# A change to a kernel

A Trainium2 kernel in raw Bass. Each change is traced through the code before it is run; then its result is given, and at the end why.

## The inputs

From the reference program:

~~~python
D_MODEL = 1024
BATCH = 1
SEQ = 512
DEPTH = 1
RWKV_HEADS = 8
RWKV_HEAD = 64
RWKV_WIDTH = RWKV_HEADS * RWKV_HEAD
DECAY_LORA = 64
AAA_LORA = 64
GATE_LORA = 128
RWKV_COLS = 3 * RWKV_WIDTH + DECAY_LORA + AAA_LORA + GATE_LORA
RWKV_SPLITS = [RWKV_WIDTH, 2 * RWKV_WIDTH, 3 * RWKV_WIDTH,
               3 * RWKV_WIDTH + DECAY_LORA, 3 * RWKV_WIDTH + DECAY_LORA + AAA_LORA]
DECAY_SCALE = 0.606531
LN_X_EPS = 64e-5
ATT_HEADS = 8
ATT_HEAD = 64
ATT_WIDTH = ATT_HEADS * ATT_HEAD
ATT_COLS = 3 * ATT_WIDTH
MOBA_BLOCK = 256
MOBA_TOPK = 3
Q_BLOCK = 128
ROPE_THETA = 10000.0
GATE_COLS = 2 * D_MODEL
IN_COLS = RWKV_COLS + ATT_COLS + GATE_COLS
N_GROUPS = 4
EXPERTS_PER_GROUP = 8
N_EXPERTS = N_GROUPS * EXPERTS_PER_GROUP
EXPERT_TOPK = 2
D_EXPERT = D_MODEL // 2
NORM_EPS = 1e-6
NEG_INF = -1e30
kernel_name = 'hybrid_rwkv7_moba_hmoe'
~~~

The reference program's inputs, by name, type and shape:

~~~text
x: float32 [1, 512, 1024]
c: float32 [1, 1024]
w_ada: float32 [1, 1024, 6144]
b_ada: float32 [1, 6144]
ln1_g: float32 [1, 1024]
ln2_g: float32 [1, 1024]
w_in: float32 [1, 1024, 5376]
mu_shift: float32 [1, 1792]
w0: float32 [1, 512]
w_lora_up: float32 [1, 64, 512]
a0: float32 [1, 512]
a_lora_up: float32 [1, 64, 512]
g_lora_up: float32 [1, 128, 512]
k_k: float32 [1, 512]
k_a: float32 [1, 512]
r_k: float32 [1, 8, 64]
lnx_g: float32 [1, 512]
lnx_b: float32 [1, 512]
q_norm_g: float32 [1, 64]
k_norm_g: float32 [1, 64]
w_br_rwkv: float32 [1, 512, 1024]
w_br_moba: float32 [1, 512, 1024]
w_out: float32 [1, 1024, 1024]
w_rg: float32 [1, 1024, 4]
b_rg: float32 [1, 4]
w_re: float32 [1, 1024, 32]
b_re: float32 [1, 32]
w1: float32 [1, 32, 1024, 512]
w3: float32 [1, 32, 1024, 512]
w2: float32 [1, 32, 512, 1024]
~~~

## The kernel

This version passes the check below. Parts that the changes do not touch are left out, as marked.

~~~python
import numpy as np
import concourse.bass as bass
from concourse import mybir
from contextlib import ExitStack
P = 128
SEQ, D = 512, 1024
TT = SEQ // P
KT = D // P
HD = 64
HEADS = 8
W = HEADS * HD
CT = W // P
# ... lines 13 to 24 left out
def shape_constants():
# ... lines 26 to 34 left out
    for n, m in enumerate([1, 2, 4, 8, 16, 32]):
# ... lines 36 to 42 left out
    half = HD // 2
# ... lines 44 to 46 left out
    tiles = lambda a: a.reshape(TT, P, HD).transpose(1, 0, 2).reshape(P, TT * HD)
# ... lines 48 to 56 left out
    parts["centre"] = eye - same / HD
    at, cols = {}, 0
    for k, v in parts.items():
        at[k] = (cols, v.shape[1])
# ... lines 61 to 63 left out
VECS = [("mu_shift", 14)] + [(n, CT) for n in ("w0", "a0", "k_k", "k_a", "r_k", "lnx_g", "lnx_b")] + [("b_ada", 2 * KT), ("ln1_g", KT), ("c", KT)]
VEC_AT = {n: (sum(k for _, k in VECS[:i]), k) for i, (n, k) in enumerate(VECS)}
VEC_COLS = sum(k for _, k in VECS)
def hybrid_layer(nc, A, out):
# ... lines 68 to 71 left out
    with ctx:
# ... lines 73 to 84 left out
        mid_r = sbr("mid_r", [P, 2 * CT * SEQ + TT * 3 * W], f32r)
        tokm_r = sbr("tokm_r", [P, TT, CT, 4, P], f32r)
# ... lines 87 to 92 left out
        bank = [banks[i // 2][:, i % 2, :] for i in range(8)]
# ... lines 94 to 102 left out
        ahat = sb("ahat", [P, CT, SEQ])
        bhat = sb("bhat", [P, CT, SEQ])
        qkv = sb("qkv", [P, TT, 3 * W])
        tokm = sb("tokm", [P, TT, CT, 4, P])
# ... lines 107 to 114 left out
        shift1, scale1 = mod1[:, 0:KT], mod1[:, KT:2 * KT]
        one = small[:, 59:60]
        squares = qkv[:, :, 0:D]
        rstd_rows = bhat[:, 0, :]
        turn_bank = (1, 0, 2, 3, 4, 5, 6, 7)
        ADA_ORDER = [0, 2, 1, 3]
        ada_turn = ADA_ORDER.index
        def ada_rows_of(n):
            t, i = ((2, 2), (2, 3), (3, 2), (3, 1))[ada_turn(n)]
            return tokm[:, t, i, :, :].rearrange("p a b -> p (a b)")
        row_heads = small[:, 56:57]
        warm = hT[:, 0, 0:P]
        xp = [ring[:, 2, i, :] for i in range(8)]
        xs = [mod[:, i, :] for i in range(8)]
        lora_wa = tokm[:, 3, 3, :, :].rearrange("p a b -> p (a b)")
        decay_end = sb("decay_end", [P, CT, NCH])
        decay_end2 = sb("decay_end2", [P, TT, HEADS])
        flat = ring[:, :, :, :].rearrange("p s k n -> p (s k n)")
        def group_part(k, at, n, heads=4):
            return flat[:, 3072 * k + at:3072 * k + at + n].rearrange("p (h n) -> p h n", h=heads)
        NG = 4
        FORMS = [flat[:, 3072 * k:3072 * k + 1024].rearrange("p (f h n) -> p f h n", f=4, h=4) for k in range(NG)]
        INV, INVT = ([group_part(k, at, 256) for k in range(NG)] for at in (1024, 1280))
        PP, XX, WU, HH = ([group_part(k, at, n) for k in range(NG)] for at, n in ((1536, 256), (1792, 256), (2048, 512), (2560, 256)))
        GG, QQ = PP, INV
        HH_OF = [flat[:, 6144 * i:6144 * i + 6144].rearrange("p (g n) -> p g n", g=2)[:, :, 2560:2816] for i in range(2)]
        STATE = xs[0].rearrange("p (h n) -> p h n", h=HEADS)
        DECAYS = mod[:, 1:5, :].rearrange("p a n -> p (a n)").rearrange("p (s h n) -> p s h n", s=TT, h=HEADS)
        gqk = zr[:, 12, 0:2 * HD].rearrange("p (a d) -> p a d", a=2)
        ssq = zr[:, 12, 128:192]
# ... lines 145 to 151 stand in the diff
        rsum = zr[:, 13, 0:2 * P].rearrange("p (b n) -> p b n", b=2)
        NUNIT = HEADS // 2 * TT
        tile_of = lambda u: TT - 1 - u % TT
        ln2_bc = zr[:, 8:10, :].rearrange("p a n -> p (a n)")
        merged = zr
        msc = [zr[:, 12 + i, :] for i in range(2)]
        ada_buf = sb("ada_buf", [P, NADA, 512])
        y_squares = ada_buf[:, 1:5, :]
        gn_rows, gn_inverse, lora_g = ada_buf[:, 0, :], ada_buf[:, 1, :], ada_buf[:, 5, :]
        gates = [ada_buf[:, i, :] for i in (2, 3, 4, 2)]
        first.close()
        NSLOT = 3
        w_ring = keep("w_ring", [P, 5, KT * DE])
        picked = keep("picked", [P, 2, D])
        xT = keep("xT", [P, KT, 2 * SLOTS])
        w_ab = keep("w_ab", [P, KT * DE])
        w_qkv = keep("w_qkv", [P, KT * DE])
        silu_a, hid = (keep(n, [SLOTS, DE]) for n in ("silu_a", "hid"))
        hidT = keep("hidT", [P, 4, SLOTS])
        slot_rows = keep("slot_rows", [SLOTS, NPASS], i32)
        row_weight = keep("row_weight", [SLOTS, NPASS])
        now = keep("now", [P, 2], i32)
        passes = keep("passes", [1, 1 + MAXOV], i32)
        pair_slots = keep("pair_slots", [P, NEXP // 2], i32)
        keep("w_pad", [P, 600 + NPASS - NEXP // 2])
        w_tok = keep("w_tok", [P, 2, KT * DE])
        W1_IN = [w_ab[:, :], w_tok[:, 1, :], w_ring[:, 4, :]]
        W3_IN = [w_tok[:, 0, :], w_ring[:, 1, :], w_qkv[:, :]]
        W2_IN = [w_ring[:, 2, :], w_ring[:, 3, :], w_ring[:, 0, :]]
        w13_view = lambda flat: flat.rearrange("p (k n) -> p k n", k=KT)
        w2_view = lambda flat: flat.rearrange("p (k n) -> p k n", k=4)
# ... lines 183 to 191 left out
        h2T_high = [ap.rearrange("p (k n) -> p k n", k=4) for ap in (
            xT_flat[:, 0:512], xT_flat[:, 512:1024], rt[:, 1024:1536], qkv.rearrange("p t n -> p (t n)")[:, 4096:4608])]
# ... lines 194 to 234 left out
        br_a, br_v, br_mm = sem("br_a"), sem("br_v"), sem("br_mm")
# ... lines 236 to 241 left out
        pt_mm, pt_a, pv_mm, pv_out = sem("pt_mm"), sem("pt_a"), sem("pv_mm"), sem("pv_out")
# ... lines 243 to 277 left out
        gn_mm, gn_v, gn_a = sem("gn_mm"), sem("gn_v"), sem("gn_a")
        w_ada = A["w_ada"].rearrange("b p (k n) -> b p k n", k=KT)
        R0, R1, R2, T0, ZR, QF, MF = 0, 1, 2, 3, 5, 6, 7
        flat_of = {R0: ring[:, 0, :, :].rearrange("p k n -> p (k n)"), R1: ring[:, 1, :, :].rearrange("p k n -> p (k n)"),
                   R2: ring[:, 2, :, :].rearrange("p k n -> p (k n)"), T0: tokm[:, 0:2, :, :, :].rearrange("p t c a b -> p (t c a b)"),
                   ZR: zr[:, 0:KT, :].rearrange("p k n -> p (k n)"), QF: qkv[:, :, :].rearrange("p t n -> p (t n)"), MF: mod[:, :, :].rearrange("p a n -> p (a n)")}
        part_of = {R0: ring_r[:, 0, :, :].rearrange("p k n -> p (k n)"), R1: ring_r[:, 1, :, :].rearrange("p k n -> p (k n)"),
                   T0: tokm_r[:, 0:2, :, :].rearrange("p t c q n -> p (t c q n)"),
                   QF: mid_r[:, 2 * CT * SEQ:], MF: mod_r[:, :, :].rearrange("p a n -> p (a n)")}
# ... lines 287 to 291 left out
        NTH_OF = {(kind, n): sum(w == v for _, _, w in FIRST[:i]) + 1 for i, (kind, n, v) in enumerate(FIRST)}
        Z_N = [256] + [384] * 4
        MIX_AT = {("z", n): KT * sum(Z_N[:n]) for n in range(5)}
        MIX_AT.update({("att", n): KT * (sum(Z_N) + 256 * n) for n in range(6)})
        mix_n = lambda kind, n: Z_N[n] if kind == "z" else 256
        def land(eng, kind, n):
            eng.wait_ge(ring_in[BUF_OF[kind, n]], 16 * NTH_OF[kind, n])
        def first_view(kind, n):
            if kind == "ada":
                return flat_of[BUF_OF[kind, n]].rearrange("p (k n) -> p k n", k=KT)
            return flat_of[BUF_OF[kind, n]][:, 0:KT * mix_n(kind, n)].rearrange("p (k n) -> p k n", k=KT)
        def parts_view(kind, n):
            size, buf = KT * mix_n(kind, n), BUF_OF[kind, n]
            lo = part_of[buf][:, 0:size]
            hi = part_of[buf][:, 4096 - 2048:4096] if kind == "att" else part_of[MF][:, 0:size] if buf == R0 else part_of[T0][:, 0:size] if buf == R1 else part_of[QF][:, 3072:3072 + size]
            return tuple(f.rearrange("p (k n) -> p k n", k=KT) for f in (hi, lo))
        items = []
        blocks_of = lambda name, k: A[name].rearrange("b p (k n) -> b p k n", k=k)
        w_gate = blocks_of("w_gate", KT)
        N_BEFORE_MERGE = len(items)
        for b, name in enumerate(("w_br_rwkv", "w_br_moba")):
            items += [(blocks_of(name, CT)[0], mg_mm, KT * (b + 1))]
            items += [(w_gate[2 * b + j], mg_mm, KT * b + 4 * (j + 1)) for j in range(2)]
        items += [(blocks_of("w_out", KT)[j], out_mm, TT * (j + 1)) for j in range(2)]
        slot_of = [2, 4, 3, 0, 4, 1, 4, 0]
        nth_in_slot = [slot_of[:i].count(v) + 1 + sum(w == v for _, _, w in FIRST) for i, v in enumerate(slot_of)]
        last_in_slot = [max([j for j in range(i) if slot_of[j] == v], default=None) for i, v in enumerate(slot_of)]
        def slot_view(i, k=KT):
            return slot_flat(slot_of[i]).rearrange("p (k n) -> p k n", k=k)
        def slot_flat(v, ring=ring, tokm=tokm):
            return (ring[:, v, :, :].rearrange("p k n -> p (k n)") if v < NRING else
                    tokm[:, (0, 2)[v - NRING]:(2, 4)[v - NRING], :, :, :].rearrange("p t c a b -> p (t c a b)"))
# ... lines 324 to 333 stand in the diff
        Z_CUTS = 2 * 5 + KT + 2 * 6
        z_cut_count = lambda n: 2 * n + (0, 4, KT)[min(n, 2)]
        z_half_count = lambda n, half: ((0, 6), (5, 7))[n][half] if n < 2 else z_cut_count(n) + half
        h_cut_count = lambda k: k + (4 if k >= 4 else 1)
        att_cut_count = lambda n: z_cut_count(5) + 2 * n
        cut_count = lambda n: Z_CUTS + 2 * n + (KT if n == 5 else 0)
        def cut_views(i):
            return tuple(slot_flat(v, ring_r, tokm_r).rearrange("p (k n) -> p k n", k=KT) for v in (CUT[CUT_OF[i]][1], slot_of[i]))
        h_hi, h_lo = x_r[:, :, :], hT_r[:, :, :]
        m_hi, m_lo = hT_r[:, :, :], zr_r[:, 0:KT, :]
        qkv_r = mid_r[:, 2 * CT * SEQ:].rearrange("p (t n) -> p t n", t=TT)
        br_hi = qkv_r[:, :, 0:D]
        y_hi = (zr_r[:, 8:8 + CT, :], qkv_r[:, :, D:D + SEQ])
        y_lo = tuple(mid_r[:, CT * SEQ * b:CT * SEQ * (b + 1)].rearrange("p (k n) -> p k n", k=CT) for b in range(2))
        y_of = (ahat, bhat)
# ... lines 349 to 355 stand in the diff
        ADA_Q = (22, 38, 54, 64)
        block = ctx.enter_context(nc.Block())
        @block.sync
        def _(sp):
            for t in range(TT):
                sp.dma_start(x[:, t, :], A["x"][P * t:P * t + P, :]).then_inc(s_sum[t], 16)
            for kind, n, buf in FIRST:
                if (kind, n) in FREE_FOR:
                    sp.wait_ge(*FREE_FOR[kind, n])
                if kind == "ada":
                    src = w_ada[n]
                else:
                    src = A["w_mix"][:, MIX_AT[kind, n]:MIX_AT[kind, n] + KT * mix_n(kind, n)].rearrange("p (k n) -> p k n", k=KT)
                if (kind, n) == ("ada", 2):
                    sp.dma_start(first_view(kind, n)[:, 0:4, :], src[:, 0:4, :]).then_inc(ring_in[buf], 16)
                    sp.dma_start(first_view(kind, n)[:, 4:KT, :], src[:, 4:KT, :]).then_inc(s_ada2, 16)
                    continue
                sp.dma_start(first_view(kind, n), src).then_inc(ring_in[buf], 16)
                if (kind, n) == ("ada", 3):
                    sp.dma_start(lora_wa[0:64, :], A["w_lora_up"]).then_inc(s_lora_w, 16)
                    sp.dma_start(lora_wa[64:128, :], A["a_lora_up"]).then_inc(s_lora_w, 16)
            sp.wait_ge(att_mm, 12)
            sp.dma_start(lora_g, A["g_lora_up"]).then_inc(s_lora_w, 16)
            def ada_pieces(first, last):
                for q in range(first, last):
                    if q >= NADA:
                        sp.wait_ge(ada_used, q - NADA + 1)
                    n, k = 4 + q // KT, q % KT
                    sp.dma_start(ada_buf[:, q % NADA, :], w_ada[n, :, k, :]).then_inc(ada_ld[q % NADA], 16)
            for i, (src, _, _) in enumerate(items):
                before = last_in_slot[i]
# ... lines 387 to 390 left out
                if i == N_BEFORE_MERGE + 2:
                    sp.wait_ge(gn_done, CT)
# ... lines 393 to 396 left out
                    sp.wait_ge(pv_out, NUNIT)
# ... lines 398 to 405 left out
                dst = slot_view(i)[:, 0:k, 0:n] if n <= 512 else slot_view(i, k)
                sp.dma_start(dst, src).then_inc(ring_in[slot_of[i]], 16)
                if i in (2, 4, 5, 6):
                    at = (2, 4, 5, 6).index(i)
# ... lines 410 to 412 left out
            def load_half(dst, src, half, landed):
                part = slice(2048 * half, 2048 * half + 2048)
                sp.dma_start(dst[:, part], src[:, part]).then_inc(landed, 16)
            def load_w13_parts(e):
                c = e % NSLOT
                for q in range(4):
                    part = slice(1024 * q, 1024 * q + 1024)
# ... lines 420 to 441 left out
            for half, done in enumerate((TT + 3, 2 * TT + 1)):
# ... lines 443 to 457 left out
            for e in (LAST - 1, LAST):
                sp.wait_ge(w2_mm, e - NSLOT + 1)
                landed = w2_part[e - LAST + 1]
                for q in range(len(landed)):
                    part = slice(4096 // len(landed) * q, 4096 // len(landed) * (q + 1))
# ... lines 463 to 482 left out
        mm_at = lambda half, e: len(MM_EVENTS) * half + MM_EVENTS.index(e) + 1
        v_at = lambda half, e: len(V_EVENTS) * half + V_EVENTS.index(e) + 1
        a_at = lambda half, e: len(A_EVENTS) * half + A_EVENTS.index(e) + 1
# ... lines 486 to 493 left out
        def _(act):
# ... lines 495 to 510 left out
            def cut_first(kind, n, half):
                if half == 0:
                    land(act, kind, n)
                ks = slice(4 * half, 4 * half + 4)
# ... lines 515 to 542 left out
            def att_copy(g):
                h, t = g // 2, 2 * (g % 2)
                act.wait_ge(att_mm, g + 1)
                act.activation(qkv[:, t:t + 2, 256 * h:256 * h + 256], bank[4 + g % 3][:, :].rearrange("p (t n) -> p t n", t=2), ACT.Copy).then_inc(att_out, 1)
# ... lines 547 to 639 left out
            for half in range(2):
                for ev in A_EVENTS:
# ... lines 642 to 644 left out
                    for k in range(NG):
# ... lines 646 to 649 left out
                        elif ev == "wu":
                            src, dst = b_[:, :], WU[k]
                        elif ev == "h":
                            src, dst = b_[:, 0:256], HH[k]
                        elif ev == "m5":
# ... lines 655 to 661 left out
                for n in range(4):
                    at = 4 * half + n
                    act.wait_ge(out_y, at + 1)
                    act.activation(y_squares[:, :, CH * at:CH * at + CH], bank[2 * n + 1][:, 0:256].rearrange("p (c t) -> p c t", c=CT), ACT.Square)
                    act.activation(ahat[:, :, CH * at:CH * at + CH], bank[2 * n + 1][:, 0:256].rearrange("p (c t) -> p c t", c=CT), ACT.Copy).then_inc(out_a, 1)
            def turned_qk(i):
                j = QK_ORDER[i]
                act.wait_ge(qk_mm, i + 1)
                act.activation((qT, kT)[j // 4][:, j % 4, :], bank[QK_BANK[i]][:, :], ACT.Copy, scale=(1.0 if j // 4 else -HD ** -0.5)).then_inc(qk_a, 1)
            def gate_out(ct):
                act.wait_ge(gn_mm, GN_MM[f"gate{ct}"])
                if ct == 3:
                    act.wait_ge(gn_done, 1)
                act.activation(gates[ct], bank[GATE_BANK[ct]][:, :], ACT.Copy).then_inc(gn_a, 1)
            for i in range(3):
                turned_qk(i)
            act.wait_ge(gn_mm, GN_MM["squares"])
            act.activation(gn_rows, bank[3][:, :], ACT.Sqrt, bias=eps_x, scale=1.0 / HD).then_inc(gn_a, 1)
            turned_qk(3)
            act.activation(small[:, 57:58], one, ACT.Exp)
            def exps(u):
                i, at = tile_of(u), 8 * (u % 4)
                if u >= 3:
                    act.wait_ge(pt_mm, u - 2)
                act.wait_ge(max_v, u + 1)
                for odd in range(2):
                    act.activation(PROB[u % 3][:, odd, 0:P * (i + 1)], banks[u % 2][:, odd, 0:P * (i + 1)], ACT.Exp, bias=stat[:, at + odd:at + odd + 1],
                                   scale=-1.0, accum_out=stat[:, at + 4 + odd:at + 5 + odd]).then_inc(exp_a, 1)
            def turned_probs(u):
                n = P * (tile_of(u) + 1)
                act.wait_ge(pt_mm, u + 1)
# ... lines 693 to 706 stand in the diff
            def cut_branch_weights(b, q):
                if q == 0:
                    ring_wait(act, br_item(b))
                cut_branch(br_hi[:, :, quarter(q)], slot_view(br_item(b), CT)[:, :, quarter(q)])
            exps(0)
            gate_out(0)
            gate_out(1)
            exps(1)
            for u in range(NUNIT):
                turned_probs(u)
                if u + 2 < NUNIT:
                    exps(u + 2)
                if u in GATE_AT:
                    gate_out(GATE_AT[u])
# ... lines 721 to 728 stand in the diff
            for j in range(2 * KT):
                act.wait_ge(mg_mm, j + 1)
                if j >= 2:
                    act.wait_ge(mg_v, j - 1)
                act.activation(msc[j % 2], bank[2 + j % 2][:, :], ACT.Sigmoid).then_inc(mg_sig, 1)
                if j >= 4 and j % 2 == 0:
                    ada_copy(2 + j // 2)
                if j == 2:
                    act.wait_ge(pv_out, NUNIT)
                    for k in range(CT):
                        cut_branch(y_hi[1][:, k, :], bhat[:, k, :])
                if j == 5:
                    for q in range(2):
                        cut_branch_weights(1, q)
                if j == KT:
                    for q in range(2, 4):
                        cut_branch_weights(1, q)
                if j in CUT_AFTER:
                    cut_item(CUT_AFTER[j])
            ada_copy(10)
            ada_copy(11)
            for k in range(KT):
                act.wait_ge(mg_v, KT + k + 1)
                if k == 0:
                    act.wait_ge(mg_mm, 2 * KT)
                cut_hi(m_hi[:, k, :], merged[:, k, :])
            cut_item(5)
            def half_square(n, t):
                act.wait_ge(x2_done, TT * n + t + 1)
                if n or t:
# ... lines 759 to 824 left out
        def _(pool):
# ... lines 826 to 831 left out
            pool.wait_ge(prep_done, CT)
            pool.wait_ge(lora_mm, 2 * CT)
# ... lines 834 to 836 left out
            heads = lambda ap: ap.rearrange("p (h d) -> p h d", d=HD)
            for i in range(2 * TT):
                t, q = i // 2, heads(qkv[:, i // 2, W * (i % 2):W * (i % 2) + W])
                seq(pool.tensor_tensor(heads(turn_buf), q, q, ALU.mult))
                n = HD // 2
# ... lines 842 to 846 left out
            pool.tensor_scalar(ssq, ssq, 1.0 / HD, NORM_EPS, ALU.mult, ALU.add).then_inc(ssq_qk, 1)
            pool.wait_ge(rstd_qk, 1)
            pool.wait_ge(s_gqk, 32)
            for i in range(2 * TT):
                t, q = i // 2, heads(qkv[:, i // 2, W * (i % 2):W * (i % 2) + W])
                bc = lambda ap: ap.unsqueeze(1).to_broadcast([P, HEADS, ap.shape[1]])
                cos2, sin2 = (bc(const(n)[:, HD * t:HD * t + HD]) for n in ("cos2", "sin2"))
                seq(pool.tensor_tensor(q, q, ssq[:, 8 * i:8 * i + 8].unsqueeze(2).to_broadcast([P, HEADS, HD]), ALU.mult))
                seq(pool.tensor_tensor(q, q, bc(gqk[:, i % 2, :]), ALU.mult))
                half = HD // 2
                t1 = heads(turn_buf)
                pool.tensor_tensor(t1[:, :, 0:half], q[:, :, half:HD], sin2[:, :, 0:half], ALU.mult)
                seq(pool.tensor_tensor(t1[:, :, half:HD], q[:, :, 0:half], sin2[:, :, half:HD], ALU.mult))
# ... lines 860 to 862 left out
            for ct in range(CT):
# ... lines 864 to 867 left out
            for ct in range(CT):
                y_ = ahat[:, ct, :]
                pool.wait_ge(gn_v, 2 + ct + 1)
                pool.wait_ge(gn_a, 1 + ct + 1)
# ... lines 872 to 903 left out
        def _(dve):
# ... lines 905 to 929 left out
            halves = lambda ap: ap.rearrange("p (a b i) -> p a b i", a=2, b=2)
            def mod1_half(b):
                dve.wait_ge(ada_mm, ADA_COLS_AT[2 + b])
                seq(dve.tensor_tensor(halves(mod1)[:, :, b, :], halves(bank[0][:, 0:16])[:, :, b, :], halves(bias1)[:, :, b, :], ALU.add))
                c = slice(4 * b, 4 * b + 4)
# ... lines 935 to 946 left out
            def cut_first(kind, n, half):
                hi_, lo_ = parts_view(kind, n)
                ks = slice(4 * half, 4 * half + 4)
# ... lines 950 to 998 left out
            def hats(ct):
# ... lines 1000 to 1002 left out
                seq(dve.tensor_tensor(bhat[:, ct, :], xp[7], xp[3], ALU.mult))
# ... lines 1004 to 1007 left out
            def ended_forms(ct):
# ... lines 1009 to 1011 left out
                dve.tensor_tensor(chunks(xp[1]), chunks(bhat[:, ct, :]), end, ALU.mult)
# ... lines 1013 to 1060 left out
            def masked_forms(half, k):
                dve.wait_ge(solve_mm[k], mm_at(half, "ab"))
                for odd in range(2):
                    dst = FORMS[k][:, :, odd::2, :].rearrange("p (i f) h n -> p i (f h) n", i=2)
                    dve.tensor_tensor(dst, bank[2 * k + odd][:, :].rearrange("p (i f n) -> p i f n", i=2, f=4), causal, ALU.mult).then_inc(solve_v[k], 1)
                dve.wait_ge(solve_v[k], v_at(half, "mo"))
                dve.tensor_tensor(FORMS[k][:, 0], FORMS[k][:, 0], bc4("eye2"), ALU.add).then_inc(solve_v[k], 1)
            def chunk_decays():
                for half in range(2):
                    for c in range(2):
                        ins = dve.tensor_copy(decay_end2[HD * c:HD * c + HD, :, half::2],
                                              decay_end[HD * half:HD * half + HD, :, c::2].rearrange("p t s -> p s t"))
# ... lines 1073 to 1076 left out
            def next_state(half, n):
                at, to = 4 * half + n, slice(HD * (1 - n % 2), HD * (1 - n % 2) + HD)
# ... lines 1079 to 1088 left out
            def queries_added(half, k):
                a_, sc, g = bank[2 * k], 2 * half + k // 2, k % 2
                dve.wait_ge(solve_mm[k], mm_at(half, "q"))
                for c in range(2):
                    rows, toks = slice(HD * c, HD * c + HD), slice(P * sc + CH * c, P * sc + CH * c + CH)
                    for odd in range(2):
                        ins = dve.tensor_tensor(QQ[k][rows, odd::2, :], f4(a_[rows, 256:512])[:, odd::2, :],
                                                zr[HD * odd:HD * odd + HD, 2 * g:2 * g + 2, toks], ALU.add)
                ins.then_inc(solve_v[k], 1)
            for half in range(2):
                for ev in V_EVENTS[3:-1]:
                    for k in range(NG):
# ... lines 1101 to 1106 left out
                        elif ev == "m0":
                            dve.wait_ge(solve_v[k], v_at(half, "tt"))
                            ins = dve.tensor_tensor(INVT[k], FORMS[k][:, 0], bc4("level0_t"), ALU.mult)
                        elif ev[0] == "p":
                            ins = dve.tensor_tensor(PP[k], f4(b_[:, 0:256]), bc4("level" + ev[1]), ALU.mult)
                        elif ev == "g":
# ... lines 1113 to 1127 left out
                    masked_forms(1, 0)
                    next_state(0, 3)
                    for k in range(1, NG):
                        masked_forms(1, k)
                else:
                    queries_added(1, 0)
                    queries_added(1, 1)
                    next_state(1, 0)
                    queries_added(1, 2)
                    next_state(1, 1)
                    queries_added(1, 3)
                    next_state(1, 2)
            def norm_inverse(half):
                c = slice(256 * half, 256 * half + 256)
                dve.wait_ge(gn_a, 1)
                dve.reciprocal(gn_inverse[:, c], gn_rows[:, c]).then_inc(gn_v, 1)
            def normed(ct):
                dve.wait_ge(gn_mm, GN_MM[f"spread{ct}"])
                dve.scalar_tensor_tensor(ahat[:, ct, :], ahat[:, ct, :], col["lnx_g"][:, ct:ct + 1], bank[7][:, :], ALU.mult, ALU.mult).then_inc(gn_v, 1)
            def row_max(u):
                at = 8 * (u % 4)
                dve.wait_ge(s_mm, u + 1)
                dve.tensor_reduce(stat[:, at:at + 2], banks[u % 2][:, :, 0:P * (tile_of(u) + 1)], AX.X, ALU.min).then_inc(max_v, 1)
            def normalised(u):
                at, n = 8 * (u % 4), P * (tile_of(u) + 1)
                dve.wait_ge(exp_a, 2 * u + 2)
                seq(dve.reciprocal(stat[:, at + 6:at + 8], stat[:, at + 4:at + 6]))
                for odd in range(2):
                    prob = PROB[u % 3][:, odd, 0:n]
                    dve.tensor_scalar(prob, prob, stat[:, at + 6 + odd:at + 7 + odd], None, ALU.mult).then_inc(rsum_v, 1)
# ... lines 1158 to 1174 stand in the diff
            normalised(0)
            norm_inverse(1)
            for u in range(NUNIT):
                if u + 2 < NUNIT:
# ... lines 1179 to 1192 stand in the diff
                if q:
                    dve.wait_ge(ada_used, q)
                else:
                    dve.wait_ge(s_bias2, 16)
                dve.scalar_tensor_tensor(mod[:, n, :], ada_buf[:, q % NADA, :], small[:, 8 + k:9 + k], mod[:, n, :], ALU.mult, ALU.add).then_inc(ada_used, 1)
            for j in range(2 * KT):
                ct = j % KT
                for q in range(4 * j, 4 * j + 4):
                    ada_piece(q)
                dve.wait_ge(mg_sig, j + 1)
                if j < KT:
                    dve.tensor_tensor(merged[:, ct, :], msc[j % 2], bank[j % 2][:, :], ALU.mult).then_inc(mg_v, 1)
                else:
                    seq(dve.tensor_tensor(msc[j % 2], msc[j % 2], bank[j % 2][:, :], ALU.mult))
                    dve.tensor_tensor(merged[:, ct, :], merged[:, ct, :], msc[j % 2], ALU.add).then_inc(mg_v, 1)
                if j == 2:
                    for k in range(CT):
                        cut_branch(y_lo[1][:, k, :], bhat[:, k, :], y_hi[1][:, k, :], 4 + k + 1)
                if j == 5:
                    for q in range(2):
                        cut_branch_weights(1, q)
                if j == KT:
                    for q in range(2, 4):
                        cut_branch_weights(1, q)
                if j in CUT_AFTER:
                    cut_item(CUT_AFTER[j])
            for k in range(KT):
                cut_lo(m_lo[:, k, :], merged[:, k, :], m_hi[:, k, :], cut_count(4) + 2 + k + 1)
            cut_item(5)
            shift2, a2 = (mod[:, i:i + 2, :].rearrange("p a n -> p (a n)") for i in (2, 4))
# ... lines 1223 to 1226 left out
            out_sc = qkv.rearrange("p t n -> p (t n)")[:, 4096:6144].rearrange("p (i n) -> p i n", i=4)
            def residual(j):
# ... lines 1229 to 1232 left out
                elif j == 0:
# ... lines 1234 to 1237 left out
            def norm2(t):
# ... lines 1239 to 1242 left out
                for n in range(2):
                    c = slice(512 * n, 512 * n + 512)
                    dve.scalar_tensor_tensor(h2[:, t, c], h2[:, t, c], ln_stat[:, 12 + t:13 + t], shift2[:, c], ALU.mult, ALU.add).then_inc(h2_v, 1)
            def gained(n, t):
                c = slice(512 * n, 512 * n + 512)
# ... lines 1248 to 1383 left out
            def rows_cut(p):
                for n in range(2):
                    c = slice(512 * n, 512 * n + 512)
# ... lines 1387 to 1435 left out
        def _(pe):
# ... lines 1437 to 1481 left out
            def three_passes(dst, a, b, k, col_a, col_b, nk=KT):
                for n, (i, l) in enumerate(((0, 0), (0, 1), (1, 0))):
                    mm = pe.matmul(dst, a[i][:, k, col_a], b[l][:, k, col_b], start=(k == 0 and n == 0), stop=(k == nk - 1 and n == 2))
                return mm
            def z_part(j, ks):
                item = 0 if j < 2 else 1 + (j - 2) // 3
                at = P * (j if j < 2 else (j - 2) % 3)
                for k in ks:
                    if j == 0:
                        pe.wait_ge(cut_v, h_cut_count(k) + 1)
                    mm = three_passes(z_bank(j)[:, :], parts_view("z", item), (h_hi, h_lo), k, slice(at, at + P), slice(0, SEQ))
                return mm
            def lora(ct):
                for i, rows in enumerate((slice(0, 64), slice(64, 128))):
# ... lines 1496 to 1520 left out
            def att_unit(u):
# ... lines 1522 to 1531 left out
                for k in range(KT):
                    mm = three_passes(bank[4 + g % 3][:, at:at + 256], (h_hi, h_lo), w, k, slice(P * t, P * t + P), slice(0, 256))
# ... lines 1534 to 1589 left out
            pe.wait_ge(prep_done, CT)
            pe.wait_ge(turn_a, TT * CT)
# ... lines 1592 to 1594 left out
            def forms(half, k):
# ... lines 1596 to 1599 left out
                for j in range(2):
                    ct = 2 * (k % 2) + j
                    for f in range(4):
                        for odd, c in ((0, 0), (1, 1), (0, 1), (1, 0)):
                            rows, toks = slice(HD * odd, HD * odd + HD), slice(P * sc + CH * c, P * sc + CH * c + CH)
                            key = (bhat[rows, ct, toks], zr[rows, 4 + ct, toks])[f % 2]
                            query = (ahat[rows, ct, toks], zr[rows, ct, toks])[f // 2]
                            mm = pe.matmul(bank[2 * k + odd][CH * c:CH * c + CH, P * f + CH * j:P * f + CH * j + CH], key, query, start=True, stop=True)
                mm.then_inc(solve_mm[k], 1)
            def solve_step(half, k, ev):
                a_, b_ = bank[2 * k], bank[2 * k + 1]
                sc = 2 * half + k // 2
                for i in range(4):
                    ct, odd = head_of(k, i)
                    hc, at = slice(HD * odd, HD * odd + HD), slice(CH * i, CH * i + CH)
                    for c in range(2):
                        rows = slice(CH * c, CH * c + CH)
# ... lines 1617 to 1619 left out
                        w_, u_ = WU[k][rows, i, 0:HD], WU[k][rows, i, HD:P]
                        if ev == "t0":
                            mm = pe.matmul(a_[rows, at], tt_, const("eye2")[rows, :], start=True, stop=True)
                        elif ev == "x":
                            mm = pe.matmul(b_[rows, at], ak, V_, start=True, stop=True)
                        elif ev[0] == "p":
                            mm = pe.matmul(b_[rows, at], tt_, inv, start=True, stop=True)
                        elif ev[0] == "n":
                            mm = pe.matmul(a_[rows, at], invt, pp, start=True, stop=True)
                        elif ev == "m5":
                            mm = pe.matmul(a_[rows, 256 + CH * i:256 + CH * i + CH], pp, invt, start=True, stop=True)
                        elif ev == "wu":
                            pe.matmul(b_[rows, P * i:P * i + HD], invt, Ah, start=True, stop=True)
                        elif ev == "gh":
# ... lines 1634 to 1636 left out
                    for c in range(2):
                        rows, other = slice(CH * c, CH * c + CH), slice(CH * (1 - c), CH * (1 - c) + CH)
# ... lines 1639 to 1641 left out
                        elif ev == "wu":
                            mm = pe.matmul(b_[rows, P * i + HD:P * i + P], INVT[k][rows, i, :], XX[k][rows, i, :], start=True, stop=True)
                        elif ev == "gh":
                            mm = pe.matmul(b_[other, at], Bt, WU[k][rows, i, HD:P], start=True, stop=False)
                    if ev == "gh":
                        for c in range(2):
                            rows, other = slice(CH * c, CH * c + CH), slice(CH * (1 - c), CH * (1 - c) + CH)
                            mm = pe.matmul(b_[other, at], tokm[rows, sc, ct, 2, hc], tokm[rows, sc, ct, 0, hc], start=False, stop=True)
                mm.then_inc(solve_mm[k], 1)
            def chain(half, n):
                at, c = 4 * half + n, n % 2
                rows, to = slice(HD * c, HD * c + HD), slice(HD * (1 - c), HD * (1 - c) + HD)
                pe.wait_ge(solve_v[n], v_at(half, "q"))
                pe.wait_ge(chain_v, at)
                for k in (2 * (n // 2), 2 * (n // 2) + 1):
                    pe.wait_ge(solve_v[k], v_at(half, "g"))
                    for i in range(4):
                        h = 4 * (k % 2) + i
                        mm = pe.matmul(bank[2 * n][to, HD * h:HD * h + HD], GG[k][rows, i, :], STATE[rows, h, :], start=True, stop=True)
                mm.then_inc(chain_mm, 1)
            def outputs(half, n):
                at, rows = 4 * half + n, slice(CH * (n % 2), CH * (n % 2) + CH)
# ... lines 1664 to 1666 left out
                for k in (2 * (n // 2), 2 * (n // 2) + 1):
                    if at:
                        pe.wait_ge(solve_v[k], v_at(half, "q"))
                    for j in range(2):
                        ct = 2 * (k % 2) + j
                        dst = [bank[2 * n + 1][HD * odd:HD * odd + HD, CH * ct:CH * ct + CH] for odd in range(2)]
                        for odd in range(2):
                            i = 2 * j + odd
                            pe.matmul(dst[odd], WU[k][rows, i, HD:P], FORMS[k][rows, 2, i, :], start=True, stop=False)
                        for odd in range(2):
                            i = 2 * j + odd
                            mm = pe.matmul(dst[odd], tokm[rows, sc, ct, 0, HD * odd:HD * odd + HD], FORMS[k][rows, 3, i, :], start=False, stop=(at == 0))
                        if at:
                            for odd in range(2):
                                i = 2 * j + odd
                                mm = pe.matmul(dst[odd], STATE[rows, 2 * ct + odd, :], QQ[k][rows, i, :], start=False, stop=True)
# ... lines 1683 to 1690 left out
            for half in range(2):
                for ev in MM_EVENTS[1:]:
                    for k in range(NG):
# ... lines 1694 to 1697 left out
                        elif ev == "p1":
                            pe.wait_ge(solve_v[k], v_at(half, "n0"))
                            pe.wait_ge(solve_a[k], a_at(half, "x"))
                        elif ev[0] == "p":
                            pe.wait_ge(solve_a[k], a_at(half, f"nm{int(ev[1]) - 1}"))
                        elif ev == "nm1":
                            pe.wait_ge(solve_v[k], v_at(half, "m0"))
                            pe.wait_ge(solve_v[k], v_at(half, "p1"))
                        elif ev[0] in "nm":
                            pe.wait_ge(solve_v[k], v_at(half, "p" + ev[-1]))
                        elif ev == "wu":
                            pe.wait_ge(solve_a[k], a_at(half, "m5"))
                        elif ev == "gh":
# ... lines 1711 to 1731 left out
            def turn_qk(i):
                j = QK_ORDER[i]
                c0 = W * (j // 4) + P * (j % 4)
                for t in range(TT):
                    if i < 2:
                        pe.wait_ge(rope_done, 2 * t + 1 + j // 4)
                    mm = pe.transpose(bank[QK_BANK[i]][:, P * t:P * t + P], qkv[:, t, c0:c0 + P], ident)
                mm.then_inc(qk_mm, 1)
            def output_gate(ct):
                pe.matmul(bank[GATE_BANK[ct]][:, :], lora_g[:, P * ct:P * ct + P], zr[:, 13, :], start=True, stop=True).then_inc(gn_mm, 1)
            def spread_inverse(ct):
                rows = slice(HD * (ct // 2), HD * (ct // 2) + HD)
                for h in range(2):
                    c = 32 * ct + 16 * h
                    mm = pe.matmul(bank[7][HD * h:HD * h + HD, :], ident[rows, c:c + 1].to_broadcast([HD, HD]), gn_inverse[rows, :], start=True, stop=True)
                mm.then_inc(gn_mm, 1)
            turn_qk(0)
            turn_qk(1)
            pe.wait_ge(out_a, NCH - 1)
            turn_qk(2)
            pe.wait_ge(out_a, NCH)
            for ct in range(CT):
                mm = pe.matmul(bank[3][32 * ct:32 * ct + 32, :], const("head_ones")[:, 48:80], y_squares[:, ct, :], start=True, stop=True)
            mm.then_inc(gn_mm, 1)
            turn_qk(3)
            def scores(u):
                p, i = u // TT, tile_of(u)
                pe.wait_ge(qk_a, 2 * (p + 1))
                if u >= 2:
                    pe.wait_ge(exp_a, 2 * (u - 1))
                n, own = P * i, slice(P * i, P * i + P)
                rows = [slice(HD * odd, HD * odd + HD) for odd in range(2)]
                for odd in range(2):
                    pe.matmul(banks[u % 2][:, odd, own], ident_bf, mask_bf, start=True, stop=False)
                for odd in range(2):
                    mm = pe.matmul(banks[u % 2][:, odd, own], qT[rows[odd], p, own], kT[rows[odd], p, own], start=False, stop=True)
                if i:
                    for odd in range(2):
                        mm = pe.matmul(banks[u % 2][:, odd, 0:n], qT[rows[odd], p, own], kT[rows[odd], p, 0:n], start=True, stop=True)
                mm.then_inc(s_mm, 1)
            def turn_probs(u):
                pe.wait_ge(rsum_v, 2 * u + 2)
                if u:
                    pe.wait_ge(pt_a, u)
                for odd in range(2):
                    for kt in range(tile_of(u) + 1):
                        mm = pe.transpose(banks[2][:, odd, P * kt:P * kt + P], PROB[u % 3][:, odd, P * kt:P * kt + P], ident)
                mm.then_inc(pt_mm, 1)
# ... lines 1780 to 1791 stand in the diff
            scores(1)
            pe.wait_ge(s_lora_w, 48)
            output_gate(0)
            pe.wait_ge(qk_a, 3)
            output_gate(1)
            pe.wait_ge(gn_a, 3)
            for u in range(NUNIT):
                if u + 2 < NUNIT:
                    scores(u + 2)
                turn_probs(u)
                if u:
                    weighted(u - 1)
                if u == 0:
                    pe.wait_ge(qk_a, 4)
                    output_gate(2)
                elif u == 1:
                    pe.wait_ge(gn_a, 4)
                    pe.wait_ge(gn_v, 2)
                    spread_inverse(0)
                elif u == 2:
                    pe.wait_ge(gn_v, 3)
                    spread_inverse(1)
                elif u == 3:
                    pe.wait_ge(gn_v, 4)
                    turn_qk(4)
                elif u == 4:
                    pe.wait_ge(qk_a, 5)
# ... lines 1819 to 1841 stand in the diff
                    pe.wait_ge(gn_done, CT)
                for k in range(CT):
                    mm = three_passes(bank[j % 2][:, :], (br_hi, br_lo(b)), (y_hi[b], y_lo[b]), k, slice(P * ct, P * ct + P), slice(0, SEQ), nk=CT)
                if j == KT - 1:
                    mm.then_inc(br_mm, 1)
            def gate(j):
                b, ct = j // KT, j % KT
                i = N_BEFORE_MERGE + 3 * b + 1 + ct // 4
                pe.wait_ge(cut_v, cut_count(CUT_OF[i]) + 2)
                for k in range(KT):
                    mm = three_passes(bank[2 + j % 2][:, :], cut_views(i), (h_hi, h_lo), k,
                                      slice(P * (ct % 4), P * (ct % 4) + P), slice(0, SEQ))
                mm.then_inc(mg_mm, 1)
            def ada_rows(n):
                pe.wait_ge(ada_used, KT * (n - 3))
                if n >= 8:
                    pe.wait_ge(ada_out, n - 7)
                pe.matmul(bank[4 + n % 4][:, :], one.to_broadcast([P, P]), mod[:, n - 4, :], start=True, stop=True).then_inc(ada_mm, 1)
            for b in range(2):
                project(KT * b)
                project(KT * b + 1)
                for ct in range(KT):
                    if ct >= 2:
                        project(KT * b + ct)
                    gate(KT * b + ct)
                    if ct % 2 and KT * b + ct > 1:
                        ada_rows(3 + (KT * b + ct) // 2)
            ada_rows(11)
            pe.wait_ge(pv_out, NUNIT)
            def turn_h2(t):
                for n in range(2):
# ... lines 1873 to 1889 left out
            def out_part(n, t, ks):
                for k in ks:
                    if n == 0 and t == 0:
                        pe.wait_ge(cut_v, cut_count(4) + 2 + k + 1)
                    mm = three_passes(bank[4 + t][:, :], (m_hi, m_lo), cut_views(len(items) - 2 + n), k, slice(P * t, P * t + P), slice(0, 512))
# ... lines 1895 to 1992 left out
            def first_products(e):
# ... lines 1994 to 1997 left out
                elif e not in IN_PARTS or e == NSLOT:
# ... lines 1999 to 2072 left out
def kernel(**inputs):
# ... lines 2074 to 2088 left out
    blocks = [w_in[:, 3 * W:RW_COLS]] + [_np.concatenate([w_in[:, W * a + P * ct:W * a + P * ct + P] for a in (1, 0, 2)], 1) for ct in range(CT)]
# ... lines 2090 to 2103 left out
~~~

## The check

Each version is built for the chip and then run in the instruction-level simulator with its race detector on. The run must end, and the outputs must be finite and agree with the reference within bounds. A version can fail by a data race, a semaphore race, a deadlock, NaN or inf, wrong values, a read of memory that it has not written, or a refusal by the build. The simulator fills memory that was never written with NaN and refuses most reads of bytes that still belong to an earlier tile.

## Change 1, to the kernel above

~~~diff
--- before.py
+++ after.py
@@ -145,7 +145,7 @@
         rms_qk = zr[:, 12, 192:256]
         stat = zr[:, 12, 256:320]
         qT, kT = (tokm[:, i, :, :, :].rearrange("p c a b -> p c (a b)") for i in range(2))
-        PROB = [flat[:, at:at + 1024].rearrange("p (o n) -> p o n", o=2) for at in (4096, 5120, 0)]
+        PROB = [flat[:, at:at + 1024].rearrange("p (o n) -> p o n", o=2) for at in (4096, 5120, 3072)]
         PROBT = [flat[:, 6144 + 1024 * b:7168 + 1024 * b].rearrange("p (o n) -> p o n", o=2) for b in range(2)]
         pair_masks = zr[:, 12, 320:448].bitcast(bf16)
         ident_bf, mask_bf = pair_masks[:, 0:P], pair_masks[:, P:2 * P]
@@ -324,10 +324,13 @@
         CUT = [(N_BEFORE_MERGE + i, slot, free) for i, slot, free in ((1, 0, 0), (2, 1, 0), (4, 2, KT), (5, 3, KT), (6, 2, KT + 4), (7, 1, 2 * KT))]
         QK_ORDER = (0, 4, 1, 5, 2, 6, 3, 7)
         QK_BANK = (4, 6, 5, 7, 7, 7, 7, 7)
-        QK_AT = {3: 4, 4: 5, 5: 6, 6: 7}
+        QK_AT = {3: 4, 4: 5, 7: 6, 8: 7}
+        BR_ORDER = (0, 2, 1, 3)
         GATE_BANK = (4, 5, 7, 7)
-        GATE_AT = {0: 2, 7: 3}
-        SPREAD_GN_AT = {1: 0, 2: 1, 8: 2, 9: 3}
+        Y_TWO = 11
+        y_bank = lambda u: bank[7] if u >= Y_TWO and u % 2 else bank[6]
+        GATE_AT = {0: 2, 5: 3}
+        SPREAD_GN_AT = {1: 0, 2: 1, 6: 2, 9: 3}
         GN_MM = {"squares": 1, "gate0": 2, "gate1": 3, "gate2": 4, "spread0": 5, "spread1": 6, "gate3": 7, "spread2": 8, "spread3": 9}
         CUT_OF = {c[0]: n for n, c in enumerate(CUT)}
         CUT_AFTER = {0: 1, KT - 2: 2, KT + 1: 3, KT + 5: 4}
@@ -349,7 +352,8 @@
         br_item = lambda b: N_BEFORE_MERGE + 3 * b
         br_lo = lambda b: ring_r[:, slot_of[br_item(b)], :, :].rearrange("p k n -> p (k n)").rearrange("p (k n) -> p k n", k=CT)
         quarter = lambda q: slice(256 * q, 256 * q + 256)
-        BR_CUT_AT = (10, 11, 12, 13)
+        BR_CUT_AT = (6, 8, 9, 10)
+        GATE_CUT_AT = 12
         Z_TILES = [12, 13] + [4 * a + ct for ct in range(CT) for a in (1, 0, 2)]
         z_bank = lambda j: bank[(4, 5, 6, 7, 3)[j] if j < 5 else 4 + (j - 5) % 3]
         ADA_LD_AT = [0] * (NADA // 2) + [sum(w == v for _, _, w in FIRST) for v in (ZR, QF, MF)]
@@ -693,14 +697,14 @@
                 if u >= 2:
                     act.wait_ge(pv_mm, u - 1)
                 act.activation(PROBT[u % 2][:, :, 0:n], banks[2][:, :, 0:n], ACT.Copy).then_inc(pt_a, 1)
-            def cut_item(n):
+            def cut_item(n, halves=(slice(0, 4), slice(4, 8))):
                 i, _, free = CUT[n]
                 ring_wait(act, i)
                 if n == 2:
                     act.wait_ge(br_mm, 1)
                 elif free:
                     act.wait_ge(mg_mm, free)
-                for half in (slice(0, 4), slice(4, 8)):
+                for half in halves:
                     cut_hi(cut_views(i)[0][:, half, :], slot_view(i)[:, half, :])
             def cut_branch(dst, src):
                 act.activation(dst, src, ACT.Copy).then_inc(br_a, 1)
@@ -721,8 +725,10 @@
                 if u in QK_AT:
                     turned_qk(QK_AT[u])
                 if u in BR_CUT_AT:
-                    cut_branch_weights(0, BR_CUT_AT.index(u))
-            cut_item(0)
+                    cut_branch_weights(0, BR_ORDER[BR_CUT_AT.index(u)])
+                if u == GATE_CUT_AT:
+                    cut_item(0, (slice(0, 4),))
+            cut_item(0, (slice(4, 8),))
             def ada_copy(n):
                 act.wait_ge(ada_mm, n + 5)
                 act.activation(mod[:, n - 4, :], bank[4 + n % 4][:, :], ACT.Copy).then_inc(ada_out, 1)
@@ -1158,17 +1164,18 @@
             def y_att(u):
                 p, i = u // TT, tile_of(u)
                 dve.wait_ge(pv_mm, u + 1)
-                dve.tensor_copy(bhat[:, p, P * i:P * i + P], bank[6][:, 0:P]).then_inc(pv_out, 1)
-            def cut_item(n):
+                dve.tensor_copy(bhat[:, p, P * i:P * i + P], y_bank(u)[:, 0:P]).then_inc(pv_out, 1)
+            def cut_item(n, halves=(0, 1)):
                 i = CUT[n][0]
-                for a, half in enumerate((slice(0, 4), slice(4, 8))):
+                for a in halves:
+                    half = slice(4 * a, 4 * a + 4)
                     cut_lo(cut_views(i)[1][:, half, :], slot_view(i)[:, half, :], cut_views(i)[0][:, half, :], cut_count(n) + a + 1)
             def cut_branch(dst, src, hi_, n):
                 dve.wait_ge(br_a, n)
                 dve.tensor_tensor(dst, src, hi_.bitcast(f32), ALU.subtract).then_inc(br_v, 1)
             def cut_branch_weights(b, q):
                 c = quarter(q)
-                cut_branch(br_lo(b)[:, :, c], slot_view(br_item(b), CT)[:, :, c], br_hi[:, :, c], 8 * b + q + 1)
+                cut_branch(br_lo(b)[:, :, c], slot_view(br_item(b), CT)[:, :, c], br_hi[:, :, c], 8 * b + (q if b else BR_ORDER.index(q)) + 1)
             row_max(0)
             norm_inverse(0)
             row_max(1)
@@ -1179,14 +1186,16 @@
                     row_max(u + 2)
                 if u + 1 < NUNIT:
                     normalised(u + 1)
-                if u - 1 in BR_CUT_AT:
-                    cut_branch_weights(0, BR_CUT_AT.index(u - 1))
                 if u:
                     y_att(u - 1)
+                if u - 1 in BR_CUT_AT:
+                    cut_branch_weights(0, BR_ORDER[BR_CUT_AT.index(u - 1)])
+                if u - 1 == GATE_CUT_AT:
+                    cut_item(0, (0,))
                 if u in SPREAD_GN_AT:
                     normed(SPREAD_GN_AT[u])
             y_att(NUNIT - 1)
-            cut_item(0)
+            cut_item(0, (1,))
             def ada_piece(q):
                 n, k = q // KT, q % KT
                 dve.wait_ge(ada_ld[q % NADA], 16 * (ADA_LD_AT[q % NADA] + q // NADA + 1))
@@ -1780,12 +1789,14 @@
             def weighted(u):
                 p, i = u // TT, tile_of(u)
                 pe.wait_ge(pt_a, u + 1)
+                if u == Y_TWO:
+                    pe.wait_ge(gn_v, 2 + CT)
                 if u:
-                    pe.wait_ge(pv_out, u)
+                    pe.wait_ge(pv_out, u if u < Y_TWO else u - 1)
                 for kt in range(i + 1):
                     for odd in range(2):
                         v = 2 * W + HD * (2 * p + odd)
-                        mm = pe.matmul(bank[6][HD * odd:HD * odd + HD, 0:P], qkv[:, kt, v:v + HD], PROBT[u % 2][:, odd, P * kt:P * kt + P], start=(kt == 0), stop=(kt == i))
+                        mm = pe.matmul(y_bank(u)[HD * odd:HD * odd + HD, 0:P], qkv[:, kt, v:v + HD], PROBT[u % 2][:, odd, P * kt:P * kt + P], start=(kt == 0), stop=(kt == i))
                 mm.then_inc(pv_mm, 1)
             scores(0)
             pe.wait_ge(gn_a, 1)
@@ -1819,23 +1830,23 @@
                     turn_qk(5)
                 elif u == 5:
                     pe.wait_ge(qk_a, 6)
+                    output_gate(3)
+                elif u == 6:
+                    pe.wait_ge(gn_a, 5)
+                    spread_inverse(2)
+                elif u == 7:
+                    pe.wait_ge(gn_v, 5)
                     turn_qk(6)
-                elif u == 6:
+                elif u == 8:
                     pe.wait_ge(qk_a, 7)
                     turn_qk(7)
-                elif u == 7:
+                elif u == 9:
                     pe.wait_ge(qk_a, 8)
-                    output_gate(3)
-                elif u == 8:
-                    pe.wait_ge(gn_a, 5)
-                    spread_inverse(2)
-                elif u == 9:
-                    pe.wait_ge(gn_v, 5)
                     spread_inverse(3)
             weighted(NUNIT - 1)
             def project(j):
                 b, ct = j // KT, j % KT
-                pe.wait_ge(br_v, 8 * b + ct // 2 + 1)
+                pe.wait_ge(br_v, 8 * b + (ct // 2 if b else BR_ORDER.index(ct // 2)) + 1)
                 if j >= 2:
                     pe.wait_ge(mg_v, j - 1)
                 if j == 0:
~~~

### Trace

1. The hunks, in order.
 - `PROB[2]` moves from ring offset 0 to 3072.
 - `QK_AT`, `GATE_AT` and `SPREAD_GN_AT` are retimed. `BR_ORDER`, `Y_TWO = 11` and `y_bank` are new.
 - `BR_CUT_AT` becomes (6, 8, 9, 10), and `GATE_CUT_AT = 12` is new.
 - ACT: `cut_item` takes halves. The branch quarters go in `BR_ORDER`, and half of item 1 is cut at u = 12.
 - DVE: `y_att` reads `y_bank(u)`. `cut_item` takes halves, the `br_a` count goes through `BR_ORDER`, and `y_att` precedes the cuts.
 - PE: `weighted` writes bank 6 or bank 7 with new waits. The bank 7 jobs at u = 5 to 9 are reordered, and `project` gets a new `br_v` count.

2. Place of `PROB[2]`. A slot is KT*512 = 4096 elements, so it now holds 3072 to 4095, the end of slot 0. `PROB[0]` starts at 4096, so there is no overlap. Which older data lay there? `FORMS[1]`, at 3072 to 4095, which PE's `outputs` read. The first write is `exps(2)`, which ACT issues after `turned_probs(0)` with its `act.wait_ge(pt_mm, 1)`. The Trainium skill's tensor engine page says matmuls complete in program order, so `pt_mm` 1 covers every earlier `outputs`. DVE's writes of FORMS fed those matmuls. Later reuse at u = 5, 8, 11, 14 keeps `pt_mm, u - 2`, which is the transposes of u-3. Closed.

3. The early half of gate item 1. `CUT[0]` is item 1, high part in slot 0, low part in place in slot 4 (`slot_of[1]` = 4, tokm tiles 2 and 3). `slice(0, 4)` of `k` is elements 0 to 2047 of slot 0. At u = 12 the live PROB buffers are 3072 to 6143 and PROBT 6144 to 8191, so no live byte is hit; the old offset 0 would have been. Group 0's solver data at 0 to 2047 was last read before `pt_mm`, as in step 2.
 The second half, 2048 to 4095, does cover `PROB[2]`. It is written after the loop, when ACT has passed `act.wait_ge(pt_mm, 16)`; `PROB[2]`'s last unit is 14, whose transposes are `pt_mm` 15. DVE's `normalised(14)` came before those through `rsum_v`. Ordered.

4. Counts of that cut. ACT makes half 0 first and half 1 second, with no other printed cut between, so the counts remain `cut_count(0) + 1` and `+ 2`. DVE passes a = 0 at its u = 13 and a = 1 after the loop: the same numbers, the same order. `gate(0)` waits `cut_count(CUT_OF[i]) + 2`, both halves. Does DVE block ACT? ACT's u = 12 needs `exps(14)`, so `max_v` 15, made by DVE at u = 12. DVE then waits at u = 13 for the ACT cut. No cycle.
 Item 1's landing rests on SP. SP's waits for items 0 and 1 are in left-out lines; the printed waits are `gn_done, CT` at item 2 and a `pv_out, NUNIT` whose item is not visible. Nothing printed ties item 1 to the end of attention.

5. Branch quarters against the transposes. `br_hi` overlies qkv columns 0 to 1023. `turn_qk(i)` reads 128 columns: i = 0..7 gives j = 0, 4, 1, 5, 2, 6, 3, 7. Quarter 0 (j 0, 1) needs i = 0, 2; quarter 2 (j 4, 5) needs i = 1, 3; quarter 1 (j 2, 3) needs i = 4, 6; quarter 3 (j 6, 7) needs i = 5, 7. ACT writes quarter 0 at u = 6 and quarter 2 at u = 8, after `turned_qk(0..3)`, each of which waited `qk_mm, i + 1`. Quarter 1 goes at u = 9, after `turned_qk(6)` at u = 7; quarter 3 at u = 10, after `turned_qk(7)` at u = 8. All readers are done. `weighted` reads columns from 2*W = 1024 on, untouched.

6. Branch counts. `br_a` goes 1 to 4 in the order 0, 2, 1, 3; DVE waits 1, 2, 3, 4 by `BR_ORDER.index(q)`. `project(0)` waits 1; ct = 2 uses quarter 1 and waits 2+1 = 3; ct = 4 uses quarter 2 and waits 2; ct = 6 waits 4. The second branch keeps 8*1 + q + 1, after four more for `y_lo[1]`. The counts agree.

7. Bank 7 through the units. u = 3: `gn_v` 4, then `turn_qk(4)`. u = 4: `qk_a` 5, then `turn_qk(5)`. u = 5: `qk_a` 6 (ACT's `turned_qk(5)` at u = 4), then `output_gate(3)`. u = 6: `gn_a` 5, which is rows 1, gates 2 to 4, then `gate_out(3)` at ACT u = 5; `spread_inverse(2)` follows. u = 7: `gn_v` 5, two inverses plus `normed(0..2)`, the last at DVE u = 6; then `turn_qk(6)`. u = 8: `qk_a` 7, `turn_qk(7)`. u = 9: `qk_a` 8, `spread_inverse(3)`. Each writer waits for the preceding reader. `GN_MM` order: gate3 is 7, spread2 is 8, spread3 is 9, as issued.
 `gate_out(3)` waits `gn_done, 1`; Pool's ct 0 needs `gn_v` 3 and `gn_a` 2, both met by u = 1.

8. Are the q and k rows ready for scores? `scores(8)` at PE u = 6 needs `qk_a` 6, from ACT u = 4. `scores(12)` at PE u = 10 needs `qk_a` 8, from ACT u = 8, whose transposes PE issued at u = 8. Neither waits on later PE work.

9. Two y banks. Units 11, 13, 15 use bank 7; the rest use bank 6. `weighted(11)`, at PE u = 12, waits `gn_v` 6: `normed(3)`, DVE u = 9, has finished with bank 7. Its `pv_out` 10 is looser, but `y_att(10)` reads bank 6, another bank. `weighted(12)` waits 11, so `y_att(10)` has left bank 6. `weighted(13)` waits 12, so `y_att(11)` has left bank 7. `weighted(15)` waits 14, covering 13. The PSUM page warns that same-bank access collides; each pair here is ordered. The two `odd` outputs fill separate quadrants, each with its own `start`.

10. After the loop, `ada_rows(6)` and `ada_rows(7)` take banks 6 and 7 at j = 7 and 9. `project(7)` waits `mg_v` 6, incremented by DVE after `y_att(15)`; the semaphore orders it. PROBT keeps `pv_mm, u - 1`, which covers u-2. Operands are PSUM reads on DVE and copies on ACT, as those engines allow. All new names are defined before use.

11. Weighing. No fault is found. The riskiest new access is `weighted(11)` into bank 7, closed by `pe.wait_ge(gn_v, 2 + CT)`; next is the half cut into slot 0, closed by `PROB[2]` at 3072. The residue is SP's unseen load waits for items 0 and 1. The forecast is a pass.

Verdict before the run: it passes the check (chance of passing: 87 in 100).

### Result

The version passed the check.

## Why change 1 passed

A near version failed with a data race:

~~~text
PsumBankConflict: PSUM bank conflict (core 0): DVE READ(banks3) and the earlier PE WRITE(banks3) both use PSUM bank 6, partitions 0-31, and nothing orders them: the earlier instruction is PE instruction #3117 and engine DVE is only synchronized with PE instructions through #3104.
Prior Instruction I-7015 :  PE Matmult wait:S[pt_a]>=2 out=[dt.float32@banks3_set+128:[[1024, 64], [1, 128]]] in=[dt.float32@ring_set+7168:[[12288, 128], [1, 128]], dt.float32@qkv_set+1024:[[6144, 128], [1, 64]]] start_tensor_calc=True stop_tensor_calc=False tile_size=(128, 64) tile_position=(0, 0) 
[cut]
~~~

From that version to this one:

~~~diff
--- before.py
+++ after.py
@@ -328,4 +328,6 @@
         BR_ORDER = (0, 2, 1, 3)
         GATE_BANK = (4, 5, 7, 7)
+        Y_TWO = 11
+        y_bank = lambda u: bank[7] if u >= Y_TWO and u % 2 else bank[6]
         GATE_AT = {0: 2, 5: 3}
         SPREAD_GN_AT = {1: 0, 2: 1, 6: 2, 9: 3}
@@ -1163,5 +1165,5 @@
                 p, i = u // TT, tile_of(u)
                 dve.wait_ge(pv_mm, u + 1)
-                dve.tensor_copy(bhat[:, p, P * i:P * i + P], bank[6][:, P * (u % 2):P * (u % 2) + P]).then_inc(pv_out, 1)
+                dve.tensor_copy(bhat[:, p, P * i:P * i + P], y_bank(u)[:, 0:P]).then_inc(pv_out, 1)
             def cut_item(n, halves=(0, 1)):
                 i = CUT[n][0]
@@ -1788,10 +1790,12 @@
                 p, i = u // TT, tile_of(u)
                 pe.wait_ge(pt_a, u + 1)
-                if u >= 2:
-                    pe.wait_ge(pv_out, u - 1)
+                if u == Y_TWO:
+                    pe.wait_ge(gn_v, 2 + CT)
+                if u:
+                    pe.wait_ge(pv_out, u if u < Y_TWO else u - 1)
                 for kt in range(i + 1):
                     for odd in range(2):
                         v = 2 * W + HD * (2 * p + odd)
-                        mm = pe.matmul(bank[6][HD * odd:HD * odd + HD, P * (u % 2):P * (u % 2) + P], qkv[:, kt, v:v + HD], PROBT[u % 2][:, odd, P * kt:P * kt + P], start=(kt == 0), stop=(kt == i))
+                        mm = pe.matmul(y_bank(u)[HD * odd:HD * odd + HD, 0:P], qkv[:, kt, v:v + HD], PROBT[u % 2][:, odd, P * kt:P * kt + P], start=(kt == 0), stop=(kt == i))
                 mm.then_inc(pv_mm, 1)
             scores(0)
~~~

The easiest place to break is the PSUM bank that `weighted(u)` writes while DVE's `y_att` still reads the previous unit. What holds it is `pe.wait_ge(pv_out, u if u < Y_TWO else u - 1)` together with `y_bank`. Units 1 to 10 share bank 6, and unit u waits for `pv_out` u, so `y_att(u - 1)` has finished. From unit 11 neighbouring units use different banks, and from unit 12 `pv_out` u - 1 means `y_att(u - 2)`, the last reader of the same bank, has finished. `pe.wait_ge(gn_v, 2 + CT)` clears bank 7 of `normed(3)` before its first use.

The near version used two 128-column ranges of bank 6 in turn and waited only from `u >= 2`, for u - 1. Its message shows a matmul waiting `S[pt_a]>=2`, so unit 1, with output at `banks3_set+128`, the second range. It met a DVE read of bank 6, partitions 0-31, likely `y_att(0)`, with nothing ordering them. The rule, in the message and on the Trainium skill's PSUM page, goes by bank and quadrant, not by address: disjoint columns do not help. On a chip that overlap raises a collision (not run).

The trace in hindsight. The forecast was right. Step 9 decided it: it recounts correctly for units 11, 12, 13 and 15 (`pv_out` 10, 11, 12 and 14, `gn_v` 6). It did not walk unit 14, which waits for `pv_out` 13, or units 1 to 10, where `pv_out` u orders bank 6, and the near version failed at unit 1; "each pair here is ordered" was therefore asserted for them, though it holds. Steps 5 to 8 recount: quarters 0, 2, 1, 3 at u = 6, 8, 9, 10, and `gn_a` 5 after gate 3. Step 4 left open SP's waits for items 0 and 1, in lines not printed; the pass settles that they neither deadlock nor race in the simulator.

To carry over. When a PSUM result is double-buffered between TensorE and VectorE, check that the two buffers lie in different banks, and recount the wait for the single-bank units, the first ones included, and again at the switch to two banks.
